# A change to a kernel

A Trainium2 kernel in Tile. Each change is traced through the code before it is run; then its result is given, and at the end why.

## The inputs

From the reference program:

~~~python
D_MODEL = 1024
BATCH = 1
SEQ = 2048
DEPTH = 1
CTX_LEN = 256
GRID_W = 64
EXPAND = 2
D_MIX = EXPAND * D_MODEL
D_S5 = D_MIX // 2
D_LRU = D_MIX - D_S5
S5_GROUP = 16
S5_GROUPS = D_S5 // S5_GROUP
S5_STATE = 64
LRU_HEADS = 16
LRU_HEAD_DIM = D_LRU // LRU_HEADS
LRU_C = 8.0
CONV_W = 4
CONV_PAD = (1, 2)
N_DIR = 2
EPS = 1e-6
kernel_name = "hybrid_s5_rglru_prefix_block"
~~~

The reference program's inputs, by name, type and shape:

~~~text
x: float32 [1, 2048, 1024]
c: float32 [1, 1024]
ctx: float32 [1, 256, 1024]
c_ctx: float32 [1024]
w_mod: float32 [1, 1024, 3072]
b_mod: float32 [1, 3072]
norm_g: float32 [1, 1024]
w_in: float32 [1, 1024, 4096]
s5_a_re: float32 [1, 2, 64, 64]
s5_a_im: float32 [1, 2, 64, 64]
s5_log_step: float32 [1, 2, 64]
s5_b_re: float32 [1, 2, 64, 64, 16]
s5_b_im: float32 [1, 2, 64, 64, 16]
s5_c_re: float32 [1, 2, 64, 16, 64]
s5_c_im: float32 [1, 2, 64, 16, 64]
s5_d: float32 [1, 1024]
s5_w_glu: float32 [1, 1024, 1024]
s5_b_glu: float32 [1, 1024]
lru_conv_w: float32 [1, 4, 1024]
lru_conv_b: float32 [1, 1024]
lru_w_a: float32 [1, 2, 16, 64, 64]
lru_b_a: float32 [1, 2, 1024]
lru_w_x: float32 [1, 2, 16, 64, 64]
lru_b_x: float32 [1, 2, 1024]
lru_lam: float32 [1, 2, 1024]
w_out: float32 [1, 2048, 1024]
final_g: float32 [1024]
~~~

## The kernel

This version passes the check below. Parts that the changes do not touch are left out, as marked.

~~~python
import math
from contextlib import ExitStack
from itertools import chain, islice
import concourse.bass as bass
import concourse.tile as tile
from concourse import mybir
from concourse.masks import make_identity
F32 = mybir.dt.float32
F32R = mybir.dt.float32r
AF = mybir.ActivationFunctionType
ALU = mybir.AluOpType
PSUM = bass.MemoryType.PSUM
DRAM = bass.MemoryType.DRAM
P = 128
D = 1024
KT = 8
# ... lines 17 to 20 left out
G = 64
NCH = 144
T = 16
TWO_PI = 2.0 * math.pi
def merge(main, *sides):
    acc = [0.0] * len(sides)
    for _ in main:
        for i, (gen, rate) in enumerate(sides):
            acc[i] += rate
            while acc[i] >= 1.0:
                acc[i] -= 1.0
                next(gen, None)
RT = {}
def drain(gen):
    if gen is not None:
        for _ in gen:
            pass
class Block:
    def __init__(self, tc, ios):
        self.tc, self.nc = tc, tc.nc
        self.io = ios
    def constants(self, cp):
        nc, io = self.nc, self.io
# ... lines 44 to 48 left out
    def columns(self, cp, tmp, rows, eng, silu=False):
        nc = self.nc
        n = sum(k for _, k in rows)
        st = tmp.tile([P, P], F32, tag="vst", bufs=2, name="vst")
# ... lines 53 to 56 left out
        if silu:
            nc.scalar.activation(out=st[0:n, :], in_=st[0:n, :], func=AF.Silu)
        ps = self.psT.tile([P, 512], F32, tag="t", name="psv")
        nc.tensor.transpose(ps[:, :n], st[:n, :], self.ident[:n, :n])
# ... lines 61 to 66 left out
    def vectors(self, cp, tmp):
        self.columns(cp, tmp, [("norm_g", 8), ("b_mod", 24), ("lru_conv_w", 32), ("lru_conv_b", 8), ("lru_b_a", 16),
                               ("lru_b_x", 16), ("lru_lam", 16), ("s5_b_glu", 8)], self.nc.gpsimd)
    def flat(self, name):
        ap = self.io[name]
# ... lines 72 to 76 left out
    def lam_consts(self, cp, tmp):
        nc, v = self.nc, self.nc.vector
        lam = self.col["lru_lam"]
        t = lambda n: tmp.tile([P, 16], F32, name=n)
# ... lines 81 to 99 left out
    def adaln(self, cp, tmp):
        nc, v = self.nc, self.nc.vector
        wm = self.io["w_mod"].rearrange("o (k p) n -> p (o k) n", p=P)
        sc = self.cond = cp.tile([P, KT, 2], F32, name="cond")
# ... lines 104 to 108 left out
        for ch in range(9):
            row = None
            if ch < 8:
                w = tmp.tile([P, KT, 256], F32, tag="wmod", bufs=3, name="wmod")
                nc.sync.dma_start(out=w, in_=wm[:, :, ch * 256:(ch + 1) * 256])
                ps = self.psM.tile([P, 512], F32, tag="mm", name="psm")
                for k in range(KT):
                    nc.tensor.matmul(ps[0:2, :256], lhsT=sc[:, k, :], rhs=w[:, k, :], start=(k == 0), stop=(k == KT - 1))
                row = tmp.tile([2, 256], F32, tag="modrow", bufs=2, name="modrow")
                v.tensor_copy(out=row, in_=ps[0:2, :256])
# ... lines 119 to 121 left out
            prev = row
            yield
        self.ga = cp.tile([P, 2, KT], F32, name="ga")
        self.sh = cp.tile([P, 2, KT], F32, name="sh")
        bm = self.col["b_mod"]
        for s in range(2):
            v.tensor_add(out=self.sh[:, s, :], in0=pm[:, 0:8, s], in1=bm[:, 0:8])
            v.tensor_add(out=self.ga[:, s, :], in0=pm[:, 8:16, s], in1=bm[:, 8:16])
            v.scalar_tensor_tensor(out=self.ga[:, s, :], in0=self.ga[:, s, :], scalar=1.0,
                                   in1=self.col["norm_g"], op0=ALU.add, op1=ALU.mult)
    def gate_row(self, pool, tmp):
# ... lines 133 to 151 stand in the diff
        xs = []
        rs = tmp.tile([P, 4], F32, tag="rs", bufs=3, name="rs")
        for i, src in enumerate(srcs):
            x = tmp.tile([P, D], F32, tag="xrow", bufs=6 if not act else 4, name="xrow")
            src(x)
            sq = tmp.tile([P, D], mybir.dt.bfloat16, tag="xf", bufs=2, name="sq")
            nc.scalar.activation(out=sq, in_=x, func=AF.Square, accum_out=rs[:, i:i + 1])
            xs.append(x)
        nc.scalar.activation(out=rs[:, :n], in_=rs[:, :n], func=AF.Sqrt, scale=1.0 / D, bias=self.eps)
        v.reciprocal(out=rs[:, :n], in_=rs[:, :n])
        for i, x in enumerate(xs):
# ... lines 163 to 166 left out
        yield
        w = n * P
        hi, lo = new()
        for k in range(KT):
            ps = self.psT.tile([P, 512], F32, tag="t", name="pst")
            for i in range(n):
                nc.tensor.transpose(ps[:, i * P:(i + 1) * P], xs[i][:, k * P:(k + 1) * P], self.ident)
            xf = tmp.tile([P, 512], F32, tag="xf", bufs=2, name="xf")
            nc.scalar.activation(out=xf[:, :w], in_=ps[:, :w], func=AF.Identity, bias=self.sh[:, s, k:k + 1],
                                 scale=self.ga[:, s, k:k + 1])
            if act:
                nc.scalar.copy(out=hi[:, k, :w], in_=xf[:, :w])
# ... lines 179 to 181 left out
            if k % 4 == 3:
                yield
    def xrows(self, q, i):
        def load(t):
            xv = self.io["x"].rearrange("o (r c) d -> c (o r) d", c=64)
            self.nc.sync.dma_start(out=t, in_=xv[16 * q + 4 * i:16 * q + 4 * i + 4])
        return load
    def ctxrows(self, i):
        def load(t):
            self.nc.sync.dma_start(out=t, in_=self.io["ctx"][0, i * P:(i + 1) * P, :])
        return load
    def wblock(self, pool, src, copy):
        nc = self.nc
        lo = pool.tile([P, KT, P], F32R, tag="wlo", bufs=2, name="wlo")
        hi = pool.tile([P, KT, P], F32R, tag="whi", bufs=2, name="whi")
        raw = pool.tile([P, KT, P], F32, tag="wraw", bufs=2, name="wraw")
        nc.sync.dma_start(out=raw, in_=src)
        copy(out=hi, in_=raw)
        nc.vector.tensor_sub(out=lo, in0=raw, in1=hi)
        return hi, lo
    def mm3(self, ps, whi, wlo, xhi, xlo, kt=KT):
# ... lines 203 to 206 left out
            nc.tensor.matmul(ps, lhsT=wlo(k), rhs=xhi(k), start=False, stop=(k == kt - 1))
    def projections(self, half, kinds):
        nc = self.nc
        win = self.io["w_in"].rearrange("o (k p) n -> p (o k) n", p=P)
# ... lines 211 to 218 stand in the diff
            tiles = [2 * half, 2 * half + 1]
            if half == 0 and kind[0] == "u":
                tiles = ["c"] + tiles
            r = slice(b * P, (b + 1) * P)
            if kind == "u_s5":
                off = 16 if half == 0 else 0
                st = self.stp.tile([P, T, 64 + off], F32, tag="st4", bufs=2, name="zst")
            elif kind == "g_s5":
                st = self.stp.tile([P, T, 64], F32, tag="st4", bufs=2, name="gst")
            for tl in tiles:
# ... lines 229 to 233 left out
                if kind in ("u_lru", "g_lru"):
                    o = self.stp.tile([P, 512], F32, tag="st2", bufs=3, name="ust")
                    if kind == "u_lru":
                        nc.scalar.copy(out=o[:, :n], in_=ps[:, :n])
# ... lines 238 to 242 left out
                elif kind == "u_s5":
                    if tl == "c":
                        nc.scalar.copy(out=st[:, ::-1, 0:16], in_=ps[:, :256].rearrange("p (c j) -> p j c", j=T))
                    else:
                        o = off + (tl % 2) * 32
                        nc.scalar.copy(out=st[:, ::-1, o:o + 32], in_=ps.rearrange("p (j r) -> p j r", j=T))
                else:
                    o = (tl % 2) * 32
                    nc.scalar.activation(out=st[:, :, o:o + 32], in_=ps.rearrange("p (j r) -> p j r", j=T),
                                         func=AF.Silu)
                if tl == tiles[0] and i + 1 < len(blocks):
                    w = weights(*blocks[i + 1])
                yield
            if kind == "u_s5":
                cs = slice(80, NCH) if half else slice(0, 80)
                for kt in range(2):
                    nc.sync.dma_start(out=self.ZU[kt, r, :, cs], in_=st[:, kt * 8:kt * 8 + 8, :])
            elif kind == "g_s5":
                nc.scalar.dma_start(out=self.GS[half][r], in_=st)
    def lru_weights(self, lp, b):
        nc = self.nc
        gw = lp.tile([P, 2, 2, P], F32, tag="gw", bufs=2, name="gw")
        nc.gpsimd.memset(gw[0:64, :, :, 64:128], 0.0)
        nc.gpsimd.memset(gw[64:128, :, :, 0:64], 0.0)
        for w, name in enumerate(("lru_w_a", "lru_w_x")):
            for e in range(2):
                src = self.io[name][0, :, 2 * b + e].rearrange("d i j -> i d j")
                nc.sync.dma_start(out=gw[e * 64:(e + 1) * 64, :, w, e * 64:(e + 1) * 64], in_=src)
        return gw
    def lru(self, lp):
# ... lines 273 to 276 left out
        cw, cb = self.col["lru_conv_w"], self.col["lru_conv_b"]
        c_, x_ = slice(0, LC), slice(X0, N)
        rows = lambda b: slice(b * P, (b + 1) * P)
        def load(b):
            gw = self.lru_weights(lp, b)
            ut = lp.tile([P, N + 3], F32, tag="ut", bufs=1, name="ut")
# ... lines 283 to 288 left out
        def conv(b, ut):
            xc = lp.tile([P, N], F32, tag="xc", bufs=1, name="xc")
            nc.scalar.activation(out=xc, in_=ut[:, 1:1 + N], func=AF.Identity, bias=cb[:, b:b + 1],
# ... lines 292 to 327 left out
        for b in range(8):
# ... lines 329 to 349 left out
            yield from range(7)
# ... lines 351 to 353 left out
            yo = lp.tile([P, T, 4, ROWS], F32, tag="rr", bufs=2, name="yo")
            for q in range(4):
                g = lp.tile([P, 512], F32, tag="gl", bufs=2, name="gl")
# ... lines 357 to 361 left out
            yield
    def s5_params(self, sp, tmp):
        nc, v = self.nc, self.nc.vector
        S, B3 = [P, G], [P, G, T]
        tt = lambda n: tmp.tile(S, F32, tag="prm_" + n, bufs=1, name="prm_" + n)
        raw = {}
        for nm in ("s5_a_re", "s5_a_im"):
            st = tmp.tile([G, 2, 64], F32, tag="prm_st", bufs=2, name="prm_st")
            nc.sync.dma_start(out=st, in_=self.io[nm][0].rearrange("d g n -> g d n"))
            ps = self.psT.tile([P, 512], F32, tag="t", name="psp")
            nc.tensor.transpose(ps[:, :G], st.rearrange("g d n -> g (d n)"), self.ident[:G, :G])
            raw[nm] = tt(nm)
            v.tensor_copy(out=raw[nm], in_=ps[:, :G])
        step = tt("step")
        for d in range(2):
            nc.sync.dma_start(out=step[d * 64:(d + 1) * 64, :],
                              in_=self.io["s5_log_step"][0, d:d + 1, :].to_broadcast([64, G]))
        yield
        ar, ai = raw["s5_a_re"], raw["s5_a_im"]
        nc.scalar.activation(out=step, in_=step, func=AF.Exp)
        mag, th, k, sn, cs, t1 = tt("mag"), tt("th"), tt("k"), tt("sn"), tt("cs"), tt("t1")
# ... lines 383 to 397 left out
        nc.scalar.activation(out=cs, in_=th, func=AF.Sin, scale=0.5)
        v.tensor_mul(out=cs, in0=cs, in1=cs)
        v.tensor_scalar(out=cs, in0=cs, scalar1=-2.0, scalar2=1.0, op0=ALU.mult, op1=ALU.add)
        self.PR = sp.tile([P, G, T], F32, name="PR")
        self.PI = sp.tile([P, G, T], F32, name="PI")
        QR = tmp.tile([P, T + 1, G], F32, name="QR")
        QI = tmp.tile([P, T + 1, G], F32, name="QI")
        v.memset(QR[:, 0, :], 1.0)
        v.memset(QI[:, 0, :], 0.0)
        v.tensor_mul(out=QR[:, 1, :], in0=mag, in1=cs)
        v.tensor_mul(out=QI[:, 1, :], in0=mag, in1=sn)
        ta = tmp.tile([P, 8, G], F32, name="ta")
        for w in (1, 2, 4, 8):
            aR, aI = (q[:, w:w + 1, :].to_broadcast([P, w, G]) for q in (QR, QI))
            xR, xI = QR[:, 1:w + 1, :], QI[:, 1:w + 1, :]
            oR, oI = QR[:, w + 1:2 * w + 1, :], QI[:, w + 1:2 * w + 1, :]
            t = ta[:, :w, :]
            v.tensor_mul(out=oR, in0=xR, in1=aR)
            v.tensor_mul(out=t, in0=xI, in1=aI)
            v.tensor_sub(out=oR, in0=oR, in1=t)
            v.tensor_mul(out=oI, in0=xR, in1=aI)
            v.tensor_mul(out=t, in0=xI, in1=aR)
            v.tensor_add(out=oI, in0=oI, in1=t)
        for q, p in ((QR, self.PR), (QI, self.PI)):
            pv = p.rearrange("p g l -> p l g")
            v.tensor_copy(out=pv[0:64], in_=q[0:64, 0:T, :])
            v.tensor_copy(out=pv[64:128, ::-1, :], in_=q[64:128, 0:T, :])
        self.A16 = self.cp.tile([P, 2, 2, G], F32, name="A16")
        for i in range(2):
# ... lines 427 to 433 stand in the diff
        v.tensor_add(out=den, in0=den, in1=t1)
        v.reciprocal(out=den, in_=den)
        v.tensor_scalar(out=nr, in0=aR, scalar1=-1.0, scalar2=None, op0=ALU.add)
        v.tensor_mul(out=cR, in0=nr, in1=ar)
        v.tensor_mul(out=t1, in0=aI, in1=ai)
        v.tensor_add(out=cR, in0=cR, in1=t1)
        v.tensor_mul(out=cR, in0=cR, in1=den)
        v.tensor_mul(out=cI, in0=aI, in1=ar)
# ... lines 442 to 448 stand in the diff
        for nm, t in (("s5_b_re", bR), ("s5_b_im", bI)):
            for d in range(2):
                nc.sync.dma_start(out=t[d * 64:(d + 1) * 64], in_=self.io[nm][0, d].rearrange("g n h -> n g h"))
# ... lines 452 to 458 stand in the diff
                ps = self.psG.tile([P, 512], F32, tag="g", name="psc")
                for a in range(4):
                    nc.tensor.transpose(ps[:, a * P:(a + 1) * P], st[:, a].rearrange("p d n -> p (d n)"), self.ident)
                nc.scalar.activation(out=tv[:, half * 4:half * 4 + 4, :], in_=ps.rearrange("p (a b) -> p a b", a=4),
                                     func=AF.Copy, scale=sign)
        nc.gpsimd.tensor_scalar(out=self.CE[:, 2], in0=self.CE[:, 0], scalar1=-1.0, scalar2=None, op0=ALU.mult)
# ... lines 465 to 479 stand in the diff
        nc, v = self.nc, self.nc.vector
        bb = [tp.tile([P, 2, 2, 2, T], F32, name=f"bblk{i}") for i in range(3)]
        for t in bb:
            v.memset(t, 0.0)
        def product(o, sh, pR, pI, x, xsw):
            t = tp.tile(sh, F32, tag="ot", bufs=1, name="ot")
# ... lines 486 to 488 left out
        def outputs(gq):
            E = tp.tile([P, 2, 4, T, T], F32, tag="E", bufs=2, name="E")
            gs = slice(4 * gq, 4 * gq + 4)
            sh = [P, 4, T, T]
            pR, pI = (p[:, gs, :].unsqueeze(3).to_broadcast(sh) for p in (self.PR, self.PI))
            for c in range(2):
                x, xsw = (self.CE[:, i, gs, :].unsqueeze(2).to_broadcast(sh) for i in (c, c + 1))
# ... lines 496 to 498 left out
        def inputs(gp, W, kt):
            gs = slice(2 * gp, 2 * gp + 2)
            sh = [P, 2, 2 * T, 8]
            pR, pI = (p[:, gs, kt * 8:kt * 8 + 8].unsqueeze(2).to_broadcast(sh) for p in (self.PR, self.PI))
            x, xsw = (self.WE[:, gs, i:i + 2, :].rearrange("p g c h -> p g (c h)").unsqueeze(3).to_broadcast(sh)
                      for i in (1, 0))
            product(W[:, kt].rearrange("p g c h j -> p g (c h) j"), sh, pR, pI, x, xsw)
        def transposed(gp, W):
            Wt = tp.tile([P, 2, 2, 2, P], F32, tag="Wt", bufs=2, name="Wt")
            for g in range(2):
                ps = self.psT.tile([P, 512], F32, tag="t", name="psw")
# ... lines 510 to 515 left out
                nc.scalar.copy(out=Wt[:, g].rearrange("p k c m -> p (k c m)"), in_=ps)
            nc.gpsimd.dma_start(out=self.WD[2 * gp:2 * gp + 2].rearrange("g p a -> p g a"),
                                in_=Wt.rearrange("p g k c m -> p g (k c m)"))
        def masked(gp):
            gs = slice(2 * gp, 2 * gp + 2)
# ... lines 521 to 527 stand in the diff
            pk = ps[:, :128].rearrange("p (a g d h) -> p a g d h", a=2, g=2, d=2)
            for a in range(2):
                for g in range(2):
                    for c in range(2):
                        nc.tensor.matmul(pk[:, a, g], lhsT=E[:, c, g, a * 8:a * 8 + 8, :].rearrange("p i h -> p (i h)"),
                                         rhs=blk[:, c, g], start=(c == 0), stop=(c == 1))
            return pk
        def keep(gp, pk, kt_sb):
            q = (gp % 2) * 2
            for a in range(2):
                v.tensor_copy(out=kt_sb[:, a, :, q:q + 2, :], in_=pk[:, a].rearrange("p g d h -> p d g h"))
        def rows(kt_sb):
            ps = self.psG.tile([P, 512], F32, tag="g", name="psk2")
            for a in range(2):
                nc.tensor.transpose(ps[:, a * P:(a + 1) * P], kt_sb[:, a].rearrange("p d g h -> p (d g h)"), self.ident)
            z = ps[0:64, 256:272]
# ... lines 544 to 550 stand in the diff
            k0 = tp.tile([64, T], F32, tag="k0", bufs=2, name="k0")
            v.scalar_tensor_tensor(out=k0, in0=self.dmask, scalar=self.d64[:, g0 // 4:g0 // 4 + 1], in1=z,
                                   op0=ALU.mult, op1=ALU.add)
            kd = self.KD[g0:g0 + 4]
            nc.gpsimd.dma_start(out=kd[:, :, 0:15, :].rearrange("g h l k -> (g h) (l k)"), in_=kk[64:128, 0:240])
            nc.gpsimd.dma_start(out=kd[:, :, 16:31, :].rearrange("g h l k -> (g h) (l k)"), in_=kk[0:64, 16:256])
# ... lines 557 to 559 left out
        for gp in range(G // 2 + 3):
# ... lines 561 to 566 left out
            pg = gp - 2
# ... lines 568 to 571 left out
            if gp < G // 2:
                blk = masked(gp)
                if gp % 2 == 0:
                    E4 = outputs(gp // 2)
                E = E4[:, :, gp % 2 * 2:gp % 2 * 2 + 2]
            yield
            if pg >= 0 and pg < G // 2:
                if pg % 2 == 0:
                    kt_sb = tp.tile([P, 2, 2, 4, T], F32, tag="kts", bufs=2, name="kts")
# ... lines 581 to 583 left out
            if gp < G // 2:
                W = tp.tile([P, 2, 2, 2, T, 8], F32, tag="W", bufs=3, name="W")
                for kt in range(2):
                    inputs(gp, W, kt)
                made[gp] = (E, W, blk)
            yield
        last = last or (quad[0], *rows(quad[1]))
        store(*last)
    def s5_skip(self, cp, tmp):
        nc, v = self.nc, self.nc.vector
        st = tmp.tile([16, 64], F32, name="dst")
        nc.sync.dma_start(out=st, in_=self.flat("s5_d").rearrange("(a b) -> a b", b=64))
        ps = self.psT.tile([P, 512], F32, tag="t", name="psd")
        nc.tensor.transpose(ps[:64, :16], st, self.ident[:16, :16])
# ... lines 598 to 602 left out
    def s5_inputs(self, gp, zt, hb):
        nc = self.nc
        for gl in range(32):
            g = hb * 32 + gl
            gi = gl % 2
            if gi == 0:
                u = self.load_u(gp, g)
                w = gp.tile([P, 2, 2, 2, P], F32, tag="t2", bufs=2, name="wt")
                nc.sync.dma_start(out=w.rearrange("p g k c m -> p g (k c m)"),
                                  in_=self.WD[g:g + 2].rearrange("g p a -> p g a"))
            ps = self.psM.tile([P, 512], F32, tag="mm", name="pw")
            pw = ps[:, :2 * NCH].rearrange("p (c n) -> p c n", c=2)
            for c in range(2):
                for kt in range(2):
                    nc.tensor.matmul(pw[:, c, :], lhsT=w[:, gi, kt, c, :], rhs=u[:, kt, gi, :],
                                     start=(kt == 0), stop=(kt == 1))
            z = zt[:, :, gl, :]
            nc.scalar.copy(out=z[0:64, :, 1:17], in_=pw[0:64, :, 0:16])
            nc.scalar.copy(out=z[64:128, :, 1:17][:, :, ::-1], in_=pw[64:128, :, 0:16])
            src = pw[:, :, 16:].rearrange("p c (q r) -> p c q r", q=4)
            nc.scalar.copy(out=z[0:64, :, 17:145].rearrange("p c (r q) -> p c q r", q=4), in_=src[0:64])
            nc.scalar.copy(out=z[64:128, :, 17:145][:, :, ::-1].rearrange("p c (r q) -> p c q r", q=4),
                           in_=src[64:128])
            yield
    def load_u(self, gp, g):
        nc = self.nc
        u = gp.tile([P, 2, 2, NCH], F32, tag="u", bufs=3, name="u")
        for kt in range(2):
            src = self.ZU[kt, g * 16:(g + 2) * 16].rearrange("(g h) j c -> (h j) g c", g=2)
# ... lines 632 to 638 stand in the diff
            cur, nxt = zt[:, :, :, s], zt[:, :, :, s + 1]
            p1 = sp.tile([P, 2, 32], F32, tag=f"p1{hb}", bufs=2, name="p1")
            p2 = sp.tile([P, 2, 32], F32, tag=f"p2{hb}", bufs=2, name="p2")
            v.tensor_mul(out=p1, in0=cur, in1=self.A16[:, 0, :, gs])
            v.tensor_mul(out=p2, in0=cur[:, ::-1, :], in1=self.A16[:, 1, :, gs])
            v.tensor_add(out=nxt, in0=nxt, in1=p1)
            v.tensor_add(out=nxt, in0=nxt, in1=p2)
            yield
    def s5_outputs(self, gp, zt, hb):
        nc = self.nc
        for gl in range(32):
            g = hb * 32 + gl
            gi = gl % 2
            if gi == 0:
                u = self.load_u(gp, g)
                e = gp.tile([P, 2, 2, T, T], F32, tag="t2", bufs=2, name="et")
                src = self.ED[g // 4].rearrange("p (c a) -> p c a", c=2)[:, :, g % 4 * 256:g % 4 * 256 + 512]
                nc.sync.dma_start(out=e.rearrange("p c g j h -> p c (g j h)"), in_=src)
                ps = self.psM.tile([P, 512], F32, tag="mm", name="py")
                py = ps.rearrange("p (g a n) -> p g a n", g=2, a=2)
            m = gp.tile([P, 2, T, T], F32, tag="mt", bufs=3, name="mt")
            kd = self.KD[g]
            for kt in range(2):
                src = bass.AP(tensor=kd.tensor, offset=kd.offset + kt * 8 * T, ap=[[31 * T, 16], [T, 8], [1, 2 * P]])
                nc.sync.dma_start(out=m[:, kt].rearrange("p j h -> p (j h)"), in_=src)
            h = gp.tile([P, 2, P], F32, tag="h", bufs=2, name="h")
            z = zt[:, :, gl, 16:144]
            hv = h.rearrange("p c (q r) -> p c q r", q=4)
            nc.scalar.copy(out=hv[0:64], in_=z[0:64].rearrange("p c (r q) -> p c q r", q=4))
            nc.scalar.copy(out=hv[64:128], in_=z[64:128][:, :, ::-1].rearrange("p c (r q) -> p c q r", q=4))
# ... lines 669 to 674 left out
                    nc.tensor.matmul(o, lhsT=ms(e[:, i, gi]), rhs=h[:, i, :], start=False, stop=(i == 1))
            if gi == 1:
                y = gp.tile([P, 4, P], F32, tag="y", bufs=2, name="y")
                nc.scalar.activation(out=y.rearrange("p a n -> p (a n)"), in_=ps, func=AF.Gelu_apprx_tanh)
# ... lines 679 to 685 stand in the diff
        out += [hi, lo]
# ... lines 687 to 692 stand in the diff
    def tok_rows(self, ap, j):
        return ap.rearrange("(r q j) d -> j q r d", q=4, j=T)[j]
    def out_lru(self, op, wl):
        nc, v = self.nc, self.nc.vector
        whi, wlo = wl
        x = self.io["x"].rearrange("o t d -> (o t) d")
        for j in range(T):
            hi, lo = self.split_rows(op, "yl", self.YL.rearrange("(b p) t -> p b t", p=P)[:, :, j * P:(j + 1) * P], P)
            ht = op.tile([P, D], F32, tag="hres", bufs=2, name="hres")
            nc.sync.dma_start(out=ht, in_=self.tok_rows(x, j))
            self.out_tile(op, hi, lo, whi, wlo, ht)
            nc.gpsimd.dma_start(out=self.HP[j], in_=ht)
            yield
    def split_rows(self, op, tag, src, n):
        nc = self.nc
        raw = op.tile([P, KT, n], F32, tag=tag + "r", bufs=1, name=tag + "r")
        hi = op.tile([P, KT, n], F32R, tag=tag + "h", bufs=2, name=tag + "h")
        lo = op.tile([P, KT, n], F32R, tag=tag + "l", bufs=2, name=tag + "l")
        nc.sync.dma_start(out=raw, in_=src)
        nc.scalar.copy(out=hi, in_=raw)
        nc.vector.tensor_sub(out=lo, in0=raw, in1=hi)
        return hi, lo
    def out_tile(self, op, hi, lo, whi, wlo, ht):
        v = self.nc.vector
        for n in range(2):
            cs = slice(n * 512, (n + 1) * 512)
# ... lines 719 to 727 stand in the diff
        bg = self.col["s5_b_glu"]
        ZD = self.ZD.rearrange("(b p) j c -> p b (j c)", p=P)
        N = 256
        def load(jp):
            y = op.tile([P, KT, N], F32, tag="y3", bufs=3, name="y3")
            for b in range(8):
                for j in range(2):
                    nc.sync.dma_start(out=y[:, b, j * P:(j + 1) * P], in_=self.YT[b * 8:(b + 1) * 8, jp * 2 + j])
            return y
        nxt = self.split(op, load(0))
        for jp in range(8):
            y, yh, yl = nxt
            gs = op.tile([P, 2, KT, 2, 64], F32, tag="gs", bufs=1, name="gs")
            for hf in range(2):
                src = self.GS[hf].rearrange("(b p) j c -> p b j c", p=P)
                nc.sync.dma_start(out=gs[:, hf], in_=src[:, :, jp * 2:jp * 2 + 2, :])
            for b in range(8):
                ps = self.psM.tile([P, 512], F32, tag="mm", name="pgl")
                bs = slice(b * P, (b + 1) * P)
                self.mm3(ps[:, :N], lambda k: ghi[:, k, bs], lambda k: glo[:, k, bs],
                         lambda k: yh[:, k, :], lambda k: yl[:, k, :])
                if b == 0 and jp < 7:
                    yn = load(jp + 1)
                sg = op.tile([P, N], F32, tag="sg", bufs=2, name="sg")
                nc.scalar.activation(out=sg, in_=ps[:, :N], func=AF.Sigmoid, bias=bg[:, b:b + 1])
                v.tensor_mul(out=y[:, b, :], in0=sg, in1=y[:, b, :])
                sv = y[:, b, :].rearrange("p (j f c) -> p f j c", j=2, f=2)
                v.tensor_mul(out=sv, in0=sv, in1=gs[:, :, b])
                if b % 2 == 1:
                    nc.gpsimd.dma_start(out=ZD[:, b - 1:b + 1, jp * N:(jp + 1) * N], in_=y[:, b - 1:b + 1, :])
                if b == 4 and jp < 7:
                    nxt = self.split(op, yn)
                yield
    def split(self, op, y):
        yh = op.tile([P, KT, 256], F32R, tag="yh", bufs=2, name="yh")
        yl = op.tile([P, KT, 256], F32R, tag="yl", bufs=2, name="yl")
        for h in range(2):
            hs = slice(h * 4, h * 4 + 4)
            self.nc.scalar.copy(out=yh[:, hs], in_=y[:, hs])
            self.nc.vector.tensor_sub(out=yl[:, hs], in0=y[:, hs], in1=yh[:, hs])
        return y, yh, yl
    def tail(self, op, hp, ws):
        nc, v = self.nc, self.nc.vector
        whi, wlo = ws
        fg = hp.tile([P, D], F32, name="fg")
        nc.sync.dma_start(out=fg, in_=self.flat("final_g").unsqueeze(0).to_broadcast([P, D]))
        out = self.io["out"].rearrange("o t d -> (o t) d")
        ZD = self.ZD.rearrange("(b p) j c -> p b (j c)", p=P)
        def load(jp):
            y = op.tile([P, KT, 256], F32, tag="y3", bufs=3, name="y3")
            nc.sync.dma_start(out=y, in_=ZD[:, :, jp * 256:(jp + 1) * 256])
            return y
        def rows(j):
            ht = hp.tile([P, D], F32, tag="ht", bufs=4, name="ht")
            nc.sync.dma_start(out=ht, in_=self.HP[j])
            return ht
        nxt = self.split(op, load(0))
        yn = load(1)
        hts = [rows(0), rows(1)]
        for jp in range(8):
            _, yh, yl = nxt
            for i in range(2):
                j = jp * 2 + i
                ht = hts.pop(0)
                cs = slice(i * P, (i + 1) * P)
                self.out_tile(hp, yh[:, :, cs], yl[:, :, cs], whi, wlo, ht)
                if i == 0 and jp < 7:
                    nxt = self.split(op, yn)
                if i == 1 and jp < 6:
                    yn = load(jp + 2)
                if j + 2 < T:
                    hts.append(rows(j + 2))
                ot = hp.tile([P, D], F32, tag="ot", bufs=2, name="ot")
                ss = hp.tile([P, 1], F32, tag="fss", bufs=2, name="fss")
                nc.scalar.activation(out=ot, in_=ht, func=AF.Square, accum_out=ss)
                nc.scalar.activation(out=ss, in_=ss, func=AF.Sqrt, scale=1.0 / D, bias=self.eps)
                v.reciprocal(out=ss, in_=ss)
                v.scalar_tensor_tensor(out=ot, in0=ht, scalar=ss, in1=fg, op0=ALU.mult, op1=ALU.mult)
                nc.gpsimd.dma_start(out=self.tok_rows(out, j), in_=ot)
                yield
    def build(self):
        tc, nc = self.tc, self.nc
        with ExitStack() as es:
            pool = lambda st, name, side="left", **k: st.enter_context(
                tc.tile_pool(name=name, bufs=k.pop("bufs", 1), **({} if "space" in k else {"side": side}), **k))
            dp = pool(es, "dram", space=DRAM)
            dt = lambda n, s: dp.tile(s, F32, name=n)
            self.U = dt("U", [D, LC + L])
            self.GL = dt("GL", [D, L])
            self.YL = dt("YL", [D, L])
            self.ZU = dt("ZU", [2, D, 8, NCH])
            self.GS = [dt("GS0", [D, T, 64]), dt("GS1", [D, T, 64])]
            self.YT = dt("YT", [G, T, T, P])
            self.ZD = dt("ZD", [D, T, P])
            self.HP = dt("HP", [T, P, D])
            self.ED = dt("ED", [G // 4, P, 2048])
            self.WD = dt("WD", [G, P, 512])
            self.KD = dt("KD", [G, T, 31, T])
            self.psM = pool(es, "psM", bufs=4, space=PSUM)
            self.psG = pool(es, "psG", bufs=2, space=PSUM)
            self.psT = pool(es, "psT", bufs=2, space=PSUM)
            self.cp = cp = pool(es, "cp")
            eW = ExitStack()
            with ExitStack() as eP, ExitStack() as eL:
                self.wp = pool(eP, "wp", "right")
                self.stp = pool(eP, "stp", "right")
                self.xh = {}
                def new(pl, q):
                    def make():
                        n = LC if q == "c" else 512
                        self.xh[q] = tuple(pl().tile([P, KT, n], F32R, name=f"x{q}{i}") for i in "hl")
                        return self.xh[q]
                    return make
                xrows = lambda q: [self.xrows(q, i) for i in range(4)]
# ... lines 842 to 857 stand in the diff
                            next(par)
                            ad = self.adaln(cp, tm)
                            for _ in range(9):
                                next(ad)
# ... lines 862 to 864 left out
                            drain(ad)
                            next(gens[1])
                            self.s5_skip(cp, tm)
                        x1["p"] = pool(eA, "xa1")
                        for g in gens:
# ... lines 870 to 877 stand in the diff
                        xb = pool(eP, "xb", "right")
                        with ExitStack() as eT:
                            tx = pool(eT, "tx2", "right")
# ... lines 881 to 934 stand in the diff
_OUTS = [((1, 2048, 1024), "float32")]
def kernel(**inputs):
    import numpy as _np
    import concourse.bacc as _bacc
# ... lines 939 to 943 left out
    for name in _INS:
        a = _np.ascontiguousarray(inputs[name])
        arrays[f"in_{name}_dram"] = a
        ios[name] = nc.dram_tensor(f"in_{name}_dram", a.shape, _mybir.dt.from_np(a.dtype), kind="ExternalInput").ap()
    shape, dtype = _OUTS[0]
    ios["out"] = nc.dram_tensor("out_0_dram", shape, _mybir.dt.from_np(_np.dtype(dtype)), kind="ExternalOutput").ap()
# ... lines 950 to 953 left out
~~~

## The check

Each version is built for the chip and then run in the instruction-level simulator with its race detector on. The run must end, and the outputs must be finite and agree with the reference within bounds. A version can fail by a data race, a semaphore race, a deadlock, NaN or inf, wrong values, a read of memory that it has not written, or a refusal by the build. The simulator fills memory that was never written with NaN and refuses most reads of bytes that still belong to an earlier tile. Tile gives a tile its slot at its first write; tiles of one tag take their slots in the order in which the code first writes them, while other ready work may be reordered; a deadlock over slots is found when the kernel is built.

## Change 1, to the kernel above

~~~diff
--- before.py
+++ after.py
@@ -133,19 +133,26 @@
         nc, v = self.nc, self.nc.vector
         wm = self.io["w_mod"].rearrange("o (k p) n -> p (o k) n", p=P)
         self.gt = pool.tile([P, D], F32, name="gt")
-        nc.sync.dma_start(out=self.gt, in_=self.io["b_mod"][0:1, 2 * D:3 * D].to_broadcast([P, D]))
-        cb = tmp.tile([P, KT, P], F32, tag="cb", name="cb")
-        v.tensor_copy(out=cb, in_=self.cond[:, :, 0].unsqueeze(2).to_broadcast([P, KT, P]))
-        for n in range(4):
-            w = tmp.tile([P, KT, 256], F32, tag="wgt", bufs=1, name="wgt")
-            nc.sync.dma_start(out=w, in_=wm[:, :, 2 * D + n * 256:2 * D + (n + 1) * 256])
+        ones = tmp.tile([1, P], F32, name="ones")
+        row = tmp.tile([1, D], F32, name="gtrow")
+        v.memset(ones, 1.0)
+        nc.sync.dma_start(out=row, in_=self.io["b_mod"][0:1, 2 * D:3 * D])
+        for n in range(8):
+            w = self.wp.tile([P, KT, P], F32, tag="wraw", bufs=2, name="wgt")
+            nc.sync.dma_start(out=w, in_=wm[:, :, 2 * D + n * P:2 * D + (n + 1) * P])
             ps = self.psT.tile([P, 512], F32, tag="t", name="psg")
             for k in range(KT):
-                nc.tensor.matmul(ps[:, :256], lhsT=cb[:, k, :], rhs=w[:, k, :],
+                nc.tensor.matmul(ps[0:1, :P], lhsT=self.cond[:, k, 0:1], rhs=w[:, k, :],
                                  start=(k == 0), stop=(k == KT - 1))
             yield
-            sl = slice(n * 256, (n + 1) * 256)
-            v.tensor_add(out=self.gt[:, sl], in0=ps[:, :256], in1=self.gt[:, sl])
+            sl = slice(n * P, (n + 1) * P)
+            v.tensor_add(out=row[:, sl], in0=ps[0:1, :P], in1=row[:, sl])
+        for n in range(2):
+            sl = slice(n * 512, (n + 1) * 512)
+            ps = self.psT.tile([P, 512], F32, tag="t", name="psg2")
+            nc.tensor.matmul(ps, lhsT=ones, rhs=row[:, sl], start=True, stop=True)
+            nc.scalar.copy(out=self.gt[:, sl], in_=ps)
+            yield
     def xhat(self, tmp, new, srcs, s, act):
         nc, v = self.nc, self.nc.vector
         n = len(srcs)
@@ -211,8 +218,8 @@
         base = {"u_s5": 0, "g_s5": D, "u_lru": 2 * D, "g_lru": 3 * D}
         def weights(kind, b):
             cs = base[kind] + b * P
-            return self.wblock(self.wp, win[:, :, cs:cs + P], nc.gpsimd.tensor_copy if half else nc.scalar.copy)
-        blocks = [(kind, b) for kind in kinds for b in range(8)]
+            return self.wblock(self.wp, win[:, :, cs:cs + P], nc.vector.tensor_copy if half else nc.scalar.copy)
+        blocks = [(kind, b) for group in kinds for b in range(8) for kind in group]
         w = weights(*blocks[0])
         for i, (kind, b) in enumerate(blocks):
             whi, wlo = w
@@ -427,7 +434,8 @@
             v.tensor_copy(out=self.A16[:, 0, i, :], in_=QR[:, T, :])
             v.tensor_scalar(out=self.A16[:, 1, i, :], in0=QI[:, T, :], scalar1=(-1.0, 1.0)[i], scalar2=None,
                             op0=ALU.mult)
-        den, cR, cI, nr = tt("den"), tt("cR"), tt("cI"), tt("nr")
+        den, nr = tt("den"), tt("nr")
+        cR, cI, a1R, a1I = (sp.tile(S, F32, name=n) for n in ("cR", "cI", "a1R", "a1I"))
         aR, aI = QR[:, 1, :], QI[:, 1, :]
         v.tensor_mul(out=den, in0=ar, in1=ar)
         v.tensor_mul(out=t1, in0=ai, in1=ai)
@@ -442,7 +450,10 @@
         v.tensor_mul(out=t1, in0=nr, in1=ai)
         v.tensor_sub(out=cI, in0=cI, in1=t1)
         v.tensor_mul(out=cI, in0=cI, in1=den)
+        v.tensor_copy(out=a1R, in_=aR)
+        v.tensor_copy(out=a1I, in_=aI)
         yield
+        sp = tmp = self.spb
         self.CE = sp.tile([P, 3] + B3[1:], F32, name="CE")
         self.WE = sp.tile([P, G, 3, T], F32, name="WE")
         bR, bI = self.WE[:, :, 0], self.WE[:, :, 1]
@@ -452,7 +463,8 @@
         for nm, q, sign in (("s5_c_re", 0, 1.0), ("s5_c_im", 1, -1.0)):
             tv = self.CE[:, q].rearrange("p (a b) h -> p a (b h)", b=8)
             for half in range(2):
-                st = tmp.tile([P, 4, 2, 64], F32, tag="cst", bufs=1, name="cst")
+                st = self.stp.tile([P, 512], F32, tag="st2", bufs=3, name="cst").rearrange(
+                    "p (a d n) -> p a d n", a=4, d=2)
                 for d in range(2):
                     src = self.io[nm][0, d, half * 32:(half + 1) * 32].rearrange("(a b) h n -> (b h) a n", b=8)
                     nc.sync.dma_start(out=st[:, :, d, :], in_=src)
@@ -465,15 +477,15 @@
         self.BR, self.BI = sp.tile(B3, F32, name="BR"), sp.tile(B3, F32, name="BI")
         def cmul(oR, oI, sR, sI, xR, xI, t):
             sR, sI = (s.unsqueeze(2).to_broadcast(B3) for s in (sR, sI))
-            nc.gpsimd.tensor_mul(out=oR, in0=xR, in1=sR)
-            nc.gpsimd.tensor_mul(out=t, in0=xI, in1=sI)
-            nc.gpsimd.tensor_sub(out=oR, in0=oR, in1=t)
-            nc.gpsimd.tensor_mul(out=oI, in0=xI, in1=sR)
-            nc.gpsimd.tensor_mul(out=t, in0=xR, in1=sI)
-            nc.gpsimd.tensor_add(out=oI, in0=oI, in1=t)
+            v.tensor_mul(out=oR, in0=xR, in1=sR)
+            v.tensor_mul(out=t, in0=xI, in1=sI)
+            v.tensor_sub(out=oR, in0=oR, in1=t)
+            v.tensor_mul(out=oI, in0=xI, in1=sR)
+            v.tensor_mul(out=t, in0=xR, in1=sI)
+            v.tensor_add(out=oI, in0=oI, in1=t)
         cmul(self.BR, self.BI, cR, cI, bR, bI, self.WE[:, :, 2])
         yield
-        cmul(self.WE[:, :, 1], self.WE[:, :, 2], aR, aI, self.BR, self.BI, self.WE[:, :, 0])
+        cmul(self.WE[:, :, 1], self.WE[:, :, 2], a1R, a1I, self.BR, self.BI, self.WE[:, :, 0])
         nc.gpsimd.tensor_scalar(out=self.WE[:, :, 0], in0=self.WE[:, :, 2], scalar1=-1.0, scalar2=None, op0=ALU.mult)
         yield
     def s5_tables(self, tp):
@@ -521,7 +533,7 @@
             blk = bb[gp % 3]
             for c, src in ((0, self.BR), (1, self.BI)):
                 for d in range(2):
-                    nc.gpsimd.tensor_copy(out=blk[d * 64:(d + 1) * 64, c, :, d, :], in_=src[d * 64:(d + 1) * 64, gs, :])
+                    nc.scalar.copy(out=blk[d * 64:(d + 1) * 64, c, :, d, :], in_=src[d * 64:(d + 1) * 64, gs, :])
             return blk
         def lags(E, blk):
             ps = self.psG.tile([P, 512], F32, tag="g", name="psk")
@@ -544,7 +556,7 @@
             lag0 = lambda a, d: kt_sb[:, a, d].rearrange("p g h -> p (g h)")
             nc.tensor.matmul(z, lhsT=lag0(0, 0), rhs=self.ident[:, 0:16], start=True, stop=False)
             nc.tensor.matmul(z, lhsT=lag0(1, 1), rhs=self.ident[:, 112:128], start=False, stop=True)
-            kk = tp.tile([P, 2 * P], F32, tag="kk", bufs=1, name="kk")
+            kk = self.stp.tile([P, 512], F32, tag="st2", bufs=3, name="kk")[:, :256]
             nc.scalar.copy(out=kk, in_=ps[:, :256])
             return z, kk
         def store(g0, z, kk):
@@ -632,7 +644,8 @@
             nc.sync.dma_start(out=u[:, kt], in_=src)
         return u
     def s5_scan(self, sp, zt, hb):
-        nc, v = self.nc, self.nc.vector
+        nc = self.nc
+        v = nc.vector
         v.memset(zt[:, :, :, 0:1], 0.0)
         gs = slice(hb * 32, hb * 32 + 32)
         for s in range(NCH):
@@ -679,7 +692,7 @@
                 dst = self.YT[g - 1:g + 1].rearrange("g (a j) h c -> (j h) (g a) c", a=2)
                 nc.scalar.dma_start(out=dst, in_=y)
             yield
-    def wfull(self, pool, rp, src, tag, out):
+    def wfull(self, pool, rp, src, tag, out, gate=False):
         nc = self.nc
         hi = pool.tile([P, KT, D], F32R, tag=tag + "hi", bufs=1, name=tag + "hi")
         lo = pool.tile([P, KT, D], F32R, tag=tag + "lo", bufs=1, name=tag + "lo")
@@ -687,6 +700,8 @@
         for k in range(KT):
             raw = rp.tile([P, D], F32, tag="wfraw", bufs=1, name="wfraw")
             nc.sync.dma_start(out=raw, in_=src[k * P:(k + 1) * P, :])
+            if gate:
+                nc.vector.tensor_mul(out=raw, in0=raw, in1=self.gt)
             nc.scalar.copy(out=hi[:, k, :], in_=raw)
             nc.vector.tensor_sub(out=lo[:, k, :], in0=raw, in1=hi[:, k, :])
             yield
@@ -719,9 +734,7 @@
             ps = self.psM.tile([P, 512], F32, tag="mm", name="po")
             self.mm3(ps, lambda k: hi[:, k, :], lambda k: lo[:, k, :],
                      lambda k: whi[:, k, cs], lambda k: wlo[:, k, cs])
-            t = op.tile([P, 512], F32, tag="otmp", bufs=2, name="otmp")
-            v.tensor_mul(out=t, in0=ps, in1=self.gt[:, cs])
-            v.tensor_add(out=ht[:, cs], in0=ht[:, cs], in1=t)
+            v.tensor_add(out=ht[:, cs], in0=ps, in1=ht[:, cs])
     def glu(self, op, wg):
         nc, v = self.nc, self.nc.vector
         ghi, glo = wg
@@ -842,16 +855,15 @@
                 with ExitStack() as eA, ExitStack() as eS:
                     xa = pool(eA, "xa")
                     sp = pool(eS, "sp", "right")
-                    tu_ = ExitStack()
-                    tu = pool(tu_, "tu", "right")
                     with ExitStack() as eX:
                         tx = pool(eX, "tx", "right")
                         x1 = {}
                         gens = [self.xhat(tx, new(lambda: xa, "c"), [self.ctxrows(i) for i in range(2)], 1, False),
                                 self.xhat(tx, new(lambda: xa, 0), xrows(0), 0, False),
                                 self.xhat(tx, new(lambda: x1["p"], 1), xrows(1), 0, False)]
-                        with ExitStack() as eT:
+                        with ExitStack() as eT, ExitStack() as eU:
                             tm = pool(eT, "tm")
+                            tu = pool(eU, "tu", "right")
                             self.constants(cp)
                             self.columns(cp, tm, [("c", 8), ("c_ctx", 8)], nc.sync, True)
                             par = self.s5_params(sp, tu)
@@ -870,8 +882,8 @@
                             drain(g)
                         self.lam_consts(cp, tx)
                     def prepare():
+                        self.spb = pool(eS, "spb", "right")
                         yield from par
-                        tu_.close()
                         with ExitStack() as eT:
                             yield from self.s5_tables(pool(eT, "tp", "right"))
                         eS.close()
@@ -881,54 +893,56 @@
                             for q in (2, 3):
                                 yield from self.xhat(tx, new(lambda: xb, q), xrows(q), 0, True)
                     side = prepare()
-                    merge(self.projections(0, ("u_lru", "u_s5", "g_lru", "g_s5")), [side, RT.get("A", 1.0)])
+                    merge(self.projections(0, (("u_lru",), ("u_s5",), ("g_lru",), ("g_s5",))), [side, RT.get("A", 1.0)])
                     drain(side)
-                lp = pool(eL, "lp")
-                side = chain(range(54), self.lru(lp))
-                merge(self.projections(1, ("u_lru", "g_lru", "u_s5", "g_s5")), [side, 4.8])
-                eP.close()
-                with ExitStack() as e3, ExitStack() as ez1, ExitStack() as ez0:
-                    gp = pool(e3, "gp", "right")
-                    zp1 = pool(ez1, "zp1", "right")
-                    zp0 = pool(ez0, "zp0", "right")
-                    zts = [zp.tile([P, 2, 32, NCH + 1], F32, name=f"z{i}") for i, zp in enumerate((zp0, zp1))]
-                    merge(self.s5_inputs(gp, zts[0], 0), [side, RT.get("L2", 1.5)])
-                    drain(side)
-                    eL.close()
-                    fp = pool(es, "fp")
+                fp = pool(es, "fp")
+                proj = self.projections(1, (("u_lru", "g_lru"), ("u_s5",), ("g_s5",)))
+                with ExitStack() as eL:
+                    lp = pool(eL, "lp")
+                    lru = self.lru(lp)
+                    gate = self.gate_row(fp, lp)
+                    merge(islice(proj, RT.get("B0", 10)), [gate, 1.0])
+                    drain(gate)
+                    merge(islice(proj, RT.get("B1", 44)), [lru, RT.get("LR", 6.5)])
+                    drain(lru)
+                with ExitStack() as e3:
+                    gp = pool(e3, "gp")
+                    zts = []
+                    def states(h):
+                        zts.append(pool(e3, f"zp{h}").tile([P, 2, 32, NCH + 1], F32, name=f"z{h}"))
+                        return self.s5_inputs(gp, zts[h], h)
+                    sin = states(0)
+                    merge(proj, [sin, RT.get("I0", 2.5)])
+                    eP.close()
+                    drain(sin)
+                    sin = states(1)
                     scans = [self.s5_scan(gp, zts[h], h) for h in range(2)]
                     outs = [self.s5_outputs(gp, zts[h], h) for h in range(2)]
                     wg = []
                     with ExitStack() as eO:
-                        wlp = pool(eO, "wlp")
+                        wlp = pool(eO, "wlp", "right")
                         wl = []
-                        load = self.wfull(wlp, wlp, self.io["w_out"][0, D:2 * D, :], "wl", wl)
-                        with ExitStack() as eT:
-                            gate = self.gate_row(fp, pool(eT, "tmp3"))
-                            merge(self.s5_inputs(gp, zts[1], 1), [scans[0], RT.get("S0", 2.0)], [load, 0.3],
-                                  [gate, RT.get("G", 0.3)])
-                            drain(gate)
+                        load = self.wfull(wlp, wlp, self.io["w_out"][0, D:2 * D, :], "wl", wl, True)
+                        merge(sin, [load, 0.4], [scans[0], RT.get("S0", 1.5)])
                         drain(load)
-                        op = pool(eO, "op")
+                        op = pool(eO, "op", "right")
                         side = self.out_lru(op, wl)
-                        merge(scans[0], [side, RT.get("O1", 0.05)])
-                        merge(scans[1], [outs[0], RT.get("Z0", 0.2)], [side, RT.get("O2", 0.02)])
+                        merge(scans[0], [side, RT.get("O1", 0.08)])
+                        merge(scans[1], [outs[0], RT.get("Z0", 0.25)], [side, RT.get("O2", 0.02)])
                         drain(outs[0])
-                        ez0.close()
-                        merge(islice(outs[1], 18), [side, RT.get("O3", 0.5)])
+                        merge(islice(outs[1], 18), [side, RT.get("O3", 0.4)])
                         drain(side)
-                    wgp = pool(eW, "wgp")
-                    load = self.wfull(wgp, pool(ez1, "wgr"), self.io["s5_w_glu"][0], "wg", wg)
+                    wgp = pool(eW, "wgp", "right")
+                    load = self.wfull(wgp, pool(e3, "wgr"), self.io["s5_w_glu"][0], "wg", wg)
                     merge(outs[1], [load, 0.7])
                     drain(load)
-                    ez1.close()
             with eW, ExitStack() as e4:
                 ws = []
-                op = pool(e4, "op2", "right")
-                wsp = pool(e4, "wsp", "right")
-                merge(self.glu(op, wg), [self.wfull(wsp, wsp, self.io["w_out"][0, 0:D, :], "ws", ws), 0.15])
+                op = pool(e4, "op2")
+                wsp = pool(e4, "wsp")
+                merge(self.glu(op, wg), [self.wfull(wsp, wsp, self.io["w_out"][0, 0:D, :], "ws", ws, True), 0.15])
                 eW.close()
-                drain(self.tail(op, pool(es, "hp"), ws))
+                drain(self.tail(op, pool(es, "hp", "right"), ws))
 _INS = ["x", "c", "ctx", "c_ctx", "w_mod", "b_mod", "norm_g", "w_in", "s5_a_re", "s5_a_im", "s5_log_step",
         "s5_b_re", "s5_b_im", "s5_c_re", "s5_c_im", "s5_d", "s5_w_glu", "s5_b_glu", "lru_conv_w", "lru_conv_b",
         "lru_w_a", "lru_b_a", "lru_w_x", "lru_b_x", "lru_lam", "w_out", "final_g"]
~~~

### Trace

1. Hunks in order.
- `gate_row`: tiles `ones` and `gtrow` in the second pool, weights in `self.wp` tag `wraw`, PSUM tag `t`; 8 + 2 yields.
- `projections`: half 1 copies on VectorE; `blocks` built from groups.
- `s5_params`: `cR, cI, a1R, a1I` in `sp`; `sp = tmp = self.spb`; `cst` in `stp` tag `st2`; `cmul` on VectorE; `a1R, a1I` in the second `cmul`.
- `s5_tables`: `masked` on ScalarE; `kk` in `st2`.
- `s5_scan`: a split assignment only.
- `wfull`: optional multiply by `self.gt`.
- `out_tile`: one add, no `otmp`.
- `build`: `tu` closes early, `spb` opens in `prepare`, `fp` opens early, lru and s5 phases are reordered, and pool sides are swapped.

2. Gate arithmetic. `lhsT=self.cond[:, k, 0:1]` is [128,1] and `rhs=w[:, k, :]` is [128,128], giving `ps[0:1, :P]`. Trip n=0 covers columns 2048..2175, n=4 2560..2687, n=7 2944..3071, so all 1024 gate columns are met. `row` starts as `b_mod` by DMA and each slice is added once. Then `ones` [1,128] and `row[:, sl]` [1,512] fill one 2 KiB bank with K=1, start and stop both set. `gt` gets each row element in every partition, the same value the old broadcast `cb` gave. The add has one PSUM input, and the Trainium skill allows VectorE at most one. Closed.

3. Does the gate finish before `gt` is read? It yields 8 + 2 = 10 times; `merge(islice(proj, 10), [gate, 1.0])` makes ten calls, then `drain(gate)` ends it. Every `wfull(..., True)` is traced later. `gt` lies in `fp`, held by `es` to the end, while `row` and `ones` lie in `lp`, read only inside the gate. `cond` is in `cp`. Closed.

4. Can the shared `wraw` tag lock? `wgt` is [P,8,128] F32, the same 4096 bytes as `raw`. Each `raw` is released by its copy and `tensor_sub`, each `wgt` by its eight matmuls. No release needs a later `wraw` tile: `raw` waits at most on `whi`/`wlo` slots freed by earlier blocks' matmuls. Closed.

5. Gating the weights. Rows of `w_out` are contraction and columns are output, so `raw[:, c] * gt[:, c]` scales output column c just as `t = ps * gt` did. Both `w_out` halves pass True, and `s5_w_glu` passes nothing. `ht = ps + ht` then holds x plus both gated halves. Closed.

6. Grouped kinds. Half 0 passes one-element tuples, so the order is unchanged and `kind` is a string. Half 1 runs u0,g0,u1,g1,...,u7,g7, then eight `u_s5`, then eight `g_s5`, two yields each: 32 + 16 + 16 = 64. Slices give 10, 44 and the last 10.

7. Does `lru` trace a DRAM read before its write? `u_b` is finished by step 4b+2, or by resumption into step 4b+3 if its store comes after the yield; `g_b` two later. `lru` starts after step 10 at 6.5 calls per step. Its yields per block, S, lie partly in omitted lines. The old order bounds them: g0 ended at step 18, and the side had made about 86 − 54 = 32 calls by then, so the `gl` read of block 0, late in its block, needs S of about 32 or more. In the new code a block takes about 32/6.5 = 4.9 steps. Block b starts near 10 + 4.9b; even if it prefetches b+1, `u_{b+1}` was done at 4b+6. First: 10 against 6. Middle b=3: 24.7 against 18. Last load, b=7 prefetched in b=6: 39.4 against 30. The `gl` read comes later still, against 4b+4. This closes on the inference that the printed version writes before it reads.

8. `s5_inputs` reads `ZU`. The `u_s5` blocks end at step 48 and block 7's `ZU` DMAs are traced on resumption to step 49. `states(0)` starts after step 54. `WD` was written in `prepare`, drained earlier. The last `GS` DMA is traced because `merge(proj, ...)` exhausts the generator before `eP.close()`. Closed.

9. Scan order. `drain(sin)` completes z0 before `scans[0]` is advanced. Thirty-two steps at 1.5 advance it 48 of 144; the next merge exhausts it. z1 is complete before `scans[1]`. `outs[0]` starts only after scan 0, and `outs[1]` after scan 1. `load` at 0.4 makes 12 calls for 8 k-tiles, then is drained. Closed.

10. Pool stacks. Right: wp, stp, sp, tx, tu; `eU` pops tu before tx. Then spb sits above sp, and tp above spb; `eS.close()` pops spb, then sp; xb follows. Left: cp, xa, xa1 popped; fp, lp popped; gp, zp0, zp1, wgr. Right again: wlp, op popped, then wgp. `e3` pops wgr, zp1, zp0, gp. Then op2 and wsp go left; wgp is popped and hp goes right. Rebinding `eL` leaves the outer, empty stack to exit by itself. Every closing is last-in first-out.

11. Is `tu` dead when `eU` closes? After the yield that follows `v.tensor_copy(out=a1I, in_=aI)`, of the tiles it makes in `sp` and `tmp` the code, `s5_tables` included, reads only `PR`, `PI`, `cR, cI, a1R, a1I`, `WE`, `CE`, `BR`, `BI`. All are in `sp` or `spb`, and `cst` is in `stp`. The old read of `aR` from `QR` is replaced by the copies. Whether `par` has reached exactly that yield depends on a further `next(par)` in the omitted lines after `next(ad)`; the printed lines cannot settle it. One yield too few would use a closed pool, one too many would lack `self.spb`. This remains a risk.

12. `st2` sharing. `cst` is [P,512] viewed as 4×2×64 = 512 elements. `kk` takes 256 of 512 columns. Can `kk`, held until `store`, block a `ust` that it needs? `store` needs `kk`, `z`, `dmask`, `d64`; none comes from a projection tile. The old `kk` had bufs=1, so at most one needs to live between `rows` and `store`, leaving two slots for `ust`, each freed by its own DMA. No cycle.

13. Engines. `masked` on ScalarE and `cmul` on VectorE use SBUF operands on matching start partitions; in-place `oR - t` is elementwise. The half-1 copy writes F32R as the neighbouring `tensor_sub` writes `lo`. Closed.

14. Space. Tables phase: +4×256 = 1024 bytes in `sp`, −1024 for `kk` (256×4, bufs 1): net zero; `tu` has gone. Output phase: z0, z1, gp, wlp and op were together before, and op loses `otmp`, 2×2048 bytes. GLU phase: the same set of pools. The lru phase grows by `gt` 4096 + `gtrow` 4096 + `ones` 512 = 8704 bytes beside lp, wp, stp and xb; lp's omitted tiles prevent a total. The s5 input beside projections is roughly 104 KiB right plus about 75 KiB left, below the usable 208 KiB.

15. Weighing. No race, wrong index or unwritten read follows from the printed lines. What remains is a build refusal, either from the 8704 bytes in the lru phase or from `par`'s position. The riskiest new access is the second `cmul` after `tu` is closed; `v.tensor_copy(out=a1R, in_=aR)` into `sp` closes it. The forecast is a pass.

Verdict before the run: it passes the check (chance of passing: 77 in 100).

### Result

The version passed the check.

## Why change 1 passed

A near version produced NaN or inf:

~~~text
NonfiniteError: GL_58 has 65536 nan elements, 100%
~~~

From that version to this one:

~~~diff
--- before.py
+++ after.py
@@ -220,5 +220,5 @@
             cs = base[kind] + b * P
             return self.wblock(self.wp, win[:, :, cs:cs + P], nc.vector.tensor_copy if half else nc.scalar.copy)
-        blocks = [(kind, b) for kind in kinds for b in range(8)]
+        blocks = [(kind, b) for group in kinds for b in range(8) for kind in group]
         w = weights(*blocks[0])
         for i, (kind, b) in enumerate(blocks):
@@ -894,8 +894,8 @@
                                 yield from self.xhat(tx, new(lambda: xb, q), xrows(q), 0, True)
                     side = prepare()
-                    merge(self.projections(0, ("u_lru", "u_s5", "g_lru", "g_s5")), [side, RT.get("A", 1.0)])
+                    merge(self.projections(0, (("u_lru",), ("u_s5",), ("g_lru",), ("g_s5",))), [side, RT.get("A", 1.0)])
                     drain(side)
                 fp = pool(es, "fp")
-                proj = self.projections(1, ("u_lru", "g_lru", "u_s5", "g_s5"))
+                proj = self.projections(1, (("u_lru", "g_lru"), ("u_s5",), ("g_s5",)))
                 with ExitStack() as eL:
                     lp = pool(eL, "lp")
~~~

The place most easily broken is `lru`'s read of `GL`, which half 1 of `projections` must have stored first. The code and the message together decide it: the DRAM tile is unwritten until that store is traced, and a read traced earlier returns the simulator's NaN.

In the near version `for kind in kinds for b in range(8)` puts all eight `u_lru` blocks first, two yields each, so `g_lru` block 0 has steps 17 and 18. `lru` starts after step 10 at rate 6.5 and has had 39 calls by the end of step 16. The message counts 65536 elements of `GL_58`, all of them NaN; that is one access and not the whole [D, L] tile, since 65536 is 128×512, the size of `g = lp.tile([P, 512], ...)`. The pair is not named; likely it is a block-0 load of columns that half 1 had not yet stored.

The passing lines, `for group in kinds for b in range(8) for kind in group` with `("u_lru", "g_lru")`, move `g_lru` block 0 to steps 3 and 4 and block 7 to steps 31 and 32. Block 0 is then stored before `lru` is advanced at all, and later blocks stay ahead of it. In the kernel before the change, `chain(range(54), self.lru(lp))` delayed `lru` for the same purpose.

On a chip. No chip run of this version is shown, and a pass in the simulator leaves that open.

The trace in hindsight. The forecast was right; step 7 decided it.

Step 7, "needs S of about 32 or more": the old order had made 81 − 54 = 27 lru calls before step 18, so 28 suffices if the `GL` store precedes the yield (left out). At 28 a block takes 4.3 steps, not 4.9; block 7's read still falls near step 44, against 32.

Step 15, "riskiest new access is the second `cmul`": the near run shows it was the `GL` read.

Steps 7, 11 and 14 rested on left-out lines. The pass settles the doubts over `par`'s position and the lru-phase space in the build.

To carry over. When a change moves a generator that reads a DRAM tile earlier or speeds it up, count the producer's yields against the consumer's calls for the first, middle and last block, because a load traced before its store reads unwritten memory.
